# A change to a kernel

A Trainium2 kernel in raw Bass. Each change is traced through the code before it is run; then its result is given, and at the end why.

## The inputs

From the reference program:

~~~python
D_MODEL = 2048
BATCH = 1
SEQ = 256
DEPTH = 2
HEAD_DIM = 128
ATTN_WIDTH = D_MODEL // 2
N_Q_HEADS = ATTN_WIDTH // HEAD_DIM
N_KV_HEADS = max(1, N_Q_HEADS // 4)
GQA_GROUP = N_Q_HEADS // N_KV_HEADS
KV_WIDTH = N_KV_HEADS * HEAD_DIM
WINDOW = 128
BLOCK = 128
GMLP_WIDTH = D_MODEL - ATTN_WIDTH
GMLP_HEAD_DIM = 128
N_GMLP_HEADS = GMLP_WIDTH // GMLP_HEAD_DIM
CHUNK = 128
IN_WIDTH = ATTN_WIDTH + 2 * KV_WIDTH + 2 * GMLP_WIDTH
D_FF = 5632
CONV_WIDTH = 3
ROPE_THETA = 10000.0
EPS = 1e-6
MASK_VALUE = -1e30
DEPTH_2 = 1
CTX_LEN = 256
GRID_W = 64
N_MOD = 6
D_MIX = D_MODEL
HY_W = D_MIX // 2
HY_GROUPS = 8
HY_ORDER = 2
HY_PROJ = (HY_ORDER + 1) * HY_W
HY_CONV = 3
HY_POS_EMB = 33
HY_FILT_H = 64
HY_TARGET = 1e-2
HY_FAST = 0.3
HY_SLOW = 1.5
SSD_W = D_MIX - HY_W
SSD_HEADDIM = 64
SSD_HEADS = SSD_W // SSD_HEADDIM
SSD_GROUPS = 2
SSD_HPG = SSD_HEADS // SSD_GROUPS
SSD_STATE = 128
SSD_CONV = 3
SSD_CHUNK = 128
SSD_XBC = SSD_W + 2 * SSD_GROUPS * SSD_STATE
def setup_inputs(seed=0):
    out = dict(first_inputs(seed))
    for name, value in second_inputs(seed + 1).items():
        if name != "x":
            out[name + "_2"] = value
    return out
def setup_inputs(seed=0):
    import zlib
    import numpy as np
    out = dict(_drawn_inputs(seed))
    spreads = {}
    factors = {'norm1_g': 3.058,
     'q_norm_g': 8.0,
     'k_norm_g': 8.0,
     'sink': 8.0,
     'sgu_ln_g': 8.0,
     'sgu_ln_b': 8.0,
     'b_s': 7.067,
     'attn_out_g': 5.664,
     'sgu_out_g': 5.943,
     'norm2_g': 5.311,
     'conv_b': 8.0,
     'ctx_2': 6.403,
     'c_ctx_2': 8.0,
     'norm1_w_2': 11.172,
     'hy_conv_b_2': 37.171,
     'filt_freq_2': 2.672,
     'hy_norm_w_2': 56.856,
     'ssd_conv_b_2': 64.0,
     'ssd_d_2': 64.0,
     'ssd_norm_w_2': 56.0,
     'norm2_w_2': 11.215}
    for name, (base, spread) in spreads.items():
        noise = np.random.default_rng([zlib.crc32(name.encode()), seed]).standard_normal(out[name].shape)
        drawn = base * np.exp(spread * noise) if base else spread * noise
        out[name] = jnp.asarray(drawn.astype(out[name].dtype))
    for name, factor in factors.items():
        out[name] = (out[name] * factor).astype(out[name].dtype)
    return out
~~~

## The kernel

This version passes the check below. Parts that the changes do not touch are left out, as marked.

~~~python
import math
import numpy as np
D, TOK, TT, P = 2048, 256, 2, 128
KT = D // P
CH = 512
NS = 4
HD, NQ, NKV = 128, 8, 2
DFF = 5632
FT = DFF // P
NPAIR = DFF // CH
EPS = 1e-6
HYW = SSW = 1024
HY_EMB, HY_HID = 33, 64
NH, PH = 16, 64
# ... lines 15 to 20 left out
    pos = np.arange(TOK)
# ... lines 22 to 43 left out
def program(nc, t, out):
# ... lines 45 to 57 left out
    def sbt(name, shape, dtype=F32, at=None):
        return sb(name, shape, dtype, at)[0]
# ... lines 60 to 62 left out
        r, at = sb(f"w_raw{s}", [P, 4, CH])
# ... lines 64 to 66 left out
        r, at = sb(f"w_hi{s}", [P, 4, CH], F32R)
# ... lines 68 to 72 left out
    band, at_band = sb("band_sb", [P, TT, TOK])
# ... lines 74 to 79 left out
    st = lambda n, k: sbt(n, [P, k])
# ... lines 81 to 93 left out
    half_rstd = sbt("half_rstd", [P, 2, TT])
# ... lines 95 to 101 stand in the diff
    in_h, U = sb("in_h", [P, KT, TOK], F32R)
    in_l = sbt("in_l", [P, KT, TOK], F32R)
    ARENA = base[0]
    a = ARENA
    def ar(name, shape, dtype=F32):
        nonlocal a
        r = sbt(name, shape, dtype, a)
        a += 4 * int(np.prod(shape[1:]))
        return r
# ... lines 111 to 115 left out
    gv = ar("gv", [P, TT, 1024])
    gu = ar("gu", [P, TT, 1024])
# ... lines 118 to 124 stand in the diff
    qkT = ar("qkT", [P, 10, TOK])
    gated = sbt("gated", [P, TT, 1024], at=at_qkT)
    at_s0 = a
    s0 = ar("scores0", [P, TT, 4, TOK])
# ... lines 129 to 134 stand in the diff
    rope_t = sbt("rope_t", [P, 2, TT, 4, 64], at=at_pT)
    ln_g = ar("ln_g", [P, 1024])
    ln_b = ar("ln_b", [P, 1024])
    wsT = ar("wsT", [P, 8, P])
    attn_end = a
    ah = sbt("ah", [P, FT, TOK], F32R, at=U)
    a = U + 4 * FT * TOK
    at_a = a
    act = ar("act", [P, FT, TOK])
    al = sbt("al", [P, FT, TOK], F32R, at=at_a)
# ... lines 145 to 152 stand in the diff
    in_f = sbt("in_f", [P, KT, TOK], at=at(16))
    hc_h = sbt("hc_h", [P, KT, TOK], F32R, at(32))
    hc_f = sbt("hc_f", [P, KT, TOK], at=at(48))
# ... lines 156 to 162 stand in the diff
    cvB = [sbt(f"cvB{i}", [P, 4, TOK], at=at(74 + 4 * i)) for i in range(2)]
# ... lines 164 to 214 left out
    w_free = [[sem(f"w_free{s}_{h}") for h in range(2)] for s in range(NS)]
    acc_free = [sem(f"acc_free{p}") for p in range(2)]
# ... lines 217 to 227 left out
    ah_s, al_s = sem("ah_s"), sem("al_s")
# ... lines 229 to 242 left out
    sin_arg, sin_s, filt_s, filtered = sem("sin_arg"), sem("sin_s"), sem("filt_s"), sem("filtered")
# ... lines 244 to 268 stand in the diff
    U_VA, U_F, U_PB, U_VB = 30, 32, 36, 40
    U_AT, U_GT, U_N2, U_UP = 42, 46, 50, 58
# ... lines 271 to 304 stand in the diff
    w_o2 = t["w_o"].rearrange("l r n -> (l r) n")
    w_up2 = t["w_up"].rearrange("l r n -> (l r) n")
    w_dn2 = t["w_down"].rearrange("l r n -> (l r) n")
    w_ada2 = t["w_ada_2"][0]
# ... lines 309 to 313 left out
    DT = 3
    SHARED = 4
    FIRST = [0, 4, 8, 12] + [13 + 5 * c for c in range(8)]
# ... lines 317 to 321 left out
    s_hyb, s_fw = (OUT0 + 2) % NS, (OUT0 + 3) % NS
# ... lines 323 to 329 stand in the diff
    def ring(n, q=0):
        return n % NS, q * 8 + (R2 + n // NS)
# ... lines 332 to 338 left out
    order = ["tab", "tab2"] + [("ctx", i) for i in range(8)] + [("x", i) for i in range(8)]
# ... lines 340 to 348 left out
    UNITS = numbered(order, UL + 2)
# ... lines 350 to 371 left out
    USES = {u: (p, 2 * AL[p] + 1 + i) for p in range(2) for i, u in enumerate(uses[p])}
# ... lines 373 to 392 left out
    def _(sp):
        def piece(src, s, r, n=4):
            for h in range(2):
                ks = slice(2 * h, min(2 * h + 2, n))
                sp.wait_ge(w_free[s][h], r)
                sp.dma_start(raw[s][:, ks], src[:, ks]).then_inc(w_loaded[s][h], 16)
# ... lines 399 to 406 left out
        for l in range(2):
# ... lines 408 to 414 left out
            sp.dma_start(staged[0:88, 1], layer_rows("conv_b", l, 88)).then_inc(staged_in, 16)
# ... lines 416 to 424 stand in the diff
                    ):
                        sp.dma_start(dst, src.rearrange("o (h d) -> o h d", h=2).to_broadcast([P, 2, 64])).then_inc(params, 16)
                    for dst, name, n in ((sink, "sink", NQ), (ln_g, "sgu_ln_g", 1024), (ln_b, "sgu_ln_b", 1024)):
# ... lines 428 to 452 stand in the diff
        sp.wait_ge(t_full[1], unit(1, U_TAB + 1)[1])
# ... lines 454 to 474 left out
        for j, (col, _, _) in enumerate(CHUNKS):
# ... lines 476 to 551 left out
    def _(act_):
        def split_hi(s, r, n=4):
            for h in range(2):
                ks = slice(2 * h, min(2 * h + 2, n))
                act_.wait_ge(w_loaded[s][h], r * 16)
                nc.scalar.activation(hi[s][:, ks], raw[s][:, ks], ACT.Copy).then_inc(w_hi[s][h], 1)
# ... lines 558 to 573 left out
        def x_squares(count, p, c):
            act_.drain()
            act_.wait_ge(acc_free[p], count)
            for i in range(TT):
                square_sum(x_sb[:, i, ds(c * CH, CH)], x_parts[:, i, ds(c, 1)]).then_inc(x_sq, 1)
# ... lines 579 to 591 left out
        for l in range(2):
            act_.wait_ge(t_full[0], unit(l, U_TAB)[1])
            nc.scalar.activation(table[:, 0:T_CB], tb[0][:, 0:T_CB], ACT.Copy)
            nc.scalar.activation(table[:, T_CB:T_CW], tb[0][:, P:P + 88], ACT.Copy).then_inc(t_free[0], 1)
            act_.wait_ge(t_full[1], unit(l, U_TAB)[1])
            nc.scalar.activation(table[:, T_CW:].rearrange("p (k f) -> p k f", k=3),
                                 tb[1][:, 0:3 * P].rearrange("p (k f) -> p k f", k=3)[:, :, 0:88], ACT.Copy).then_inc(t_free[1], 1)
            act_.drain()
            gained_hi(l, U_N1, 0, KT, T_N1)
# ... lines 601 to 609 stand in the diff
                        act_.wait_ge(t_full[b], k)
                        nc.scalar.activation(wsT[:, 4 * i:4 * i + 4].rearrange("p h q -> p (h q)"), tb[b][:], ACT.Copy).then_inc(t_free[b], 1)
                if c == 4:
                    for i in range(TT):
                        b, k = unit(l, U_QKB + i)
                        act_.wait_ge(t_full[b], k)
                        nc.scalar.activation(qkT[:, 4:8, i * P:(i + 1) * P], tb[b][:].rearrange("p (h q) -> p h q", h=4), ACT.Copy).then_inc(t_free[b], 1)
                if c in (5, 6):
                    g = c - 5
                    act_.wait_ge(smax, l * 2 + g + 1)
                    for i in range(TT):
                        for h in range(4):
                            nc.scalar.activation(scores[g][:, i, h], scores[g][:, i, h], ACT.Exp,
# ... lines 623 to 635 stand in the diff
                        act_.wait_ge(t_full[b], k)
                        nc.scalar.activation(qkT[:, 8:10, i * P:(i + 1) * P], tb[b][:, 0:256].rearrange("p (h q) -> p h q", h=2), ACT.Copy).then_inc(t_free[b], 1)
                if c == 5:
                    for i in range(4):
# ... lines 640 to 646 stand in the diff
                        nc.scalar.activation(qk[:, i, 8:10].rearrange("p h d -> p (h d)"), src[:, 0:256], ACT.Copy).then_inc(acc_free[p], 1)
                        nc.scalar.activation(v_sb[:, i], src[:, 256:512], ACT.Copy).then_inc(acc_free[p], 1)
                    elif c < 3:
                        nc.scalar.activation(qk[:, i, 2 * c:2 * c + 4].rearrange("p h d -> p (h d)"), src[:], ACT.Copy).then_inc(acc_free[p], 1)
                    else:
                        dst = gv if c < 5 else gu
                        o = CH * ((c - 3) % 2)
                        nc.scalar.activation(dst[:, i, o:o + CH], src[:], ACT.Gelu_apprx_tanh).then_inc(acc_free[p], 1)
# ... lines 655 to 669 left out
# ... lines 670 to 683 stand in the diff
                for u in range(2):
                    act_.wait_ge(t_full[u], tk)
                    if c == 0 and u == 0:
                        act_.wait_ge(act_s, l * NPAIR + j + 1)
                    for f in range(2 * u, 2 * u + 2):
# ... lines 689 to 702 stand in the diff
                split_up(3)
                split_up(4)
                split_up(5)
                product_done(3)
                for k in range(TT):
                    nc.scalar.activation(y[0][:, k], acc[0][k][:], ACT.Copy).then_inc(acc_free[0], 1)
                split_up(6)
                centre(j, 0)
                split_up(7)
                for u in range(2):
                    act_.wait_ge(t_free[u], tk + 1)
                nc.scalar.activation(cv[0][:], cv[0][:], ACT.Silu).then_inc(silu_s, 1)
                split_up(8)
                split_up(9)
                product_done(7)
# ... lines 718 to 743 stand in the diff
            for h in range(2):
                act_.wait_ge(w_loaded[s][h], r * 16)
                v = (lambda w: dt_view(w, h)) if n == FIRST[DT] else lambda w: w[:, 2 * h:2 * h + 2]
                nc.scalar.activation(v(hi[s]), v(raw[s]), ACT.Copy).then_inc(w_hi[s][h], 1)
# ... lines 748 to 774 left out
        for u, at_, n in (("tab", V_N1, V_CW), ("tab2", V_CW, 108)):
# ... lines 776 to 860 left out
        for name, kt0, col in (("ssd", 8, V_SSD), ("hy", 0, V_HY)):
# ... lines 862 to 908 left out
    def _(dve):
        def split_lo(s, r, n=4):
            for h in range(2):
                ks = slice(2 * h, min(2 * h + 2, n))
                dve.wait_ge(w_hi[s][h], r)
                nc.vector.tensor_tensor(lo[s][:, ks], raw[s][:, ks], hi[s][:, ks].bitcast(F32), ALU.subtract).then_inc(w_lo[s][h], 1)
# ... lines 915 to 924 left out
        def normalise(l, k, sq):
# ... lines 926 to 928 left out
            nc.vector.tensor_scalar(x_ss[:], x_ss[:], 1.0 / D, EPS, ALU.mult, ALU.add).then_inc(stat, 1)
# ... lines 930 to 943 stand in the diff
                nc.vector.tensor_tensor(at, at, acc[p][i][:], ALU.add).then_inc(acc_free[p], 1)
        nc.vector.memset(staged[:], 0.0).then_inc(staged_clear, 1)
        for s in range(NS):
            for h in range(2):
                dve.sem_inc(w_free[s][h], 1)
# ... lines 949 to 955 left out
        def c_sums(dst, src, k0, n):
            for k in range(n):
# ... lines 958 to 962 left out
# ... lines 963 to 974 stand in the diff
                    else:
                        a = nc.vector.scalar_tensor_tensor(ada_sum[v][:], raw[s][:, k], c, ada_sum[v][:], ALU.mult, ALU.add)
            a.then_inc(w_hi[s][half], 1)
            dve.drain().then_inc(w_lo[s][half], 1)
# ... lines 979 to 984 stand in the diff
            gained_lo(l, U_N1, 0, KT, T_N1, 0)
            a0, a1 = l * AL[0] + 1, l * AL[1] + 1
# ... lines 987 to 1037 left out
            def spatial(i):
                for u in range(2):
                    b, k = unit(l, U_F + 2 * i + u)
                    dve.wait_ge(t_full[b], k)
                    nc.vector.tensor_tensor(gated[:, i, u * CH:(u + 1) * CH].rearrange("p (h d) -> p h d", h=4),
# ... lines 1043 to 1050 stand in the diff
                        nc.vector.tensor_tensor(rope_c[:, w], cos[:].unsqueeze(2).to_broadcast([P, TT, 2, 64]),
                                                gqk[:, w].unsqueeze(1).to_broadcast([P, TT, 2, 64]), ALU.mult)
# ... lines 1053 to 1055 left out
                if c == 2:
                    dve.wait_ge(acc_free[1], a1 + 4)
# ... lines 1058 to 1061 left out
                if c == 3:
                    dve.wait_ge(acc_free[0], a0 + 4)
                    head_sums(4, 4, 12, 1.0, HD * EPS).then_inc(stat, 1)
                if c == 6:
                    dve.wait_ge(rstd, l * 7 + 4)
                    for i in range(TT):
                        nc.vector.tensor_scalar(gv[:, i], gv[:, i], ln_mv[:, i, 0:1], ln_rstd[:, i:i + 1], ALU.subtract, ALU.mult)
                    dve.drain()
# ... lines 1070 to 1076 stand in the diff
                    rope(4, 4, 0).then_inc(roped_s, 1)
                if c == 5:
                    dve.wait_ge(rstd, l * 7 + 3)
                    scale_scores(1, 0)
# ... lines 1081 to 1087 stand in the diff
                    dve.drain()
# ... lines 1089 to 1092 left out
                if c == 5:
# ... lines 1094 to 1100 stand in the diff
                if c == 5:
                    maxima(1)
                    dve.wait_ge(acc_free[0], a0 + 6)
                    dve.wait_ge(acc_free[1], a1 + 6)
# ... lines 1105 to 1120 left out
            for m in range(2):
# ... lines 1122 to 1127 left out
                for i in range(TT):
# ... lines 1129 to 1142 stand in the diff
                cid = val(dve, l * (8 * NPAIR) + j * 8)
# ... lines 1144 to 1155 left out
            def finish_pair(j):
                outer_taps(j, 1)
# ... lines 1158 to 1226 stand in the diff
                dve.wait_ge(w_hi[s][h], r)
                v = (lambda w: dt_view(w, h)) if n == FIRST[DT] else lambda w: w[:, 2 * h:2 * h + 2]
                nc.vector.tensor_tensor(v(lo[s]), v(raw[s]), v(hi[s]).bitcast(F32), ALU.subtract).then_inc(w_lo[s][h], 1)
# ... lines 1230 to 1256 left out
        def taps2(n, s):
# ... lines 1258 to 1260 left out
            for u in range(tiles_of((n, s)) // 2):
                b, _ = UNITS["F", n, s, u]
# ... lines 1263 to 1586 left out
    def _(pe):
        def product(p, s, r, ah_, al_, k0, n, ktn):
            for k in range(n):
                kt = k0 + k
                if k % 2 == 0:
                    pe.wait_ge(w_lo[s][k // 2], r)
                for i in range(TT):
                    tok = slice(i * P, (i + 1) * P)
                    nc.tensor.matmul(acc[p][i][:], ah_[:, kt, tok], hi[s][:, k], start=(kt == 0), stop=False)
                    nc.tensor.matmul(acc[p][i][:], ah_[:, kt, tok], lo[s][:, k], start=False, stop=False)
# ... lines 1597 to 1606 stand in the diff
            last.then_inc(ada_post, 1)
# ... lines 1608 to 1629 left out
        for l in range(2):
# ... lines 1631 to 1635 left out
            def inputs_ready(u_end):
                for u in (u_end - 2, u_end - 1):
                    b, k = unit(l, u)
                    pe.wait_ge(t_free[b], k + 1)
# ... lines 1640 to 1670 left out
            inputs_ready(U_N1 + 8)
# ... lines 1672 to 1682 stand in the diff
# ... lines 1683 to 1721 left out
# ... lines 1722 to 1735 stand in the diff
            turn_normed1(l, U_N2)
            def turn_chunk(j, c):
                pe.wait_ge(acc_free[c], l * AL[c] + j * 2 + (reads[c] + 2))
                for u in range(2):
                    pe.wait_ge(t_free[u], l * (UL // 2) + j * 2 + (U_UP // 2 + 2 + c))
                    for f in range(2 * u, 2 * u + 2):
                        for i in range(TT):
# ... lines 1743 to 1752 stand in the diff
                    if n == 0:
# ... lines 1754 to 1760 stand in the diff
                    if n == 4:
                        turn_chunk(j, 0)
            inputs_ready(U_UP)
# ... lines 1764 to 1785 stand in the diff
                pe.wait_ge(w_lo[s][h], r)
                if n == FIRST[DT]:
                    wh, wl, ks = dt_view(hi[s], h), dt_view(lo[s], h), range(KT // 2)
                else:
                    wh, wl, ks = hi[s][:, 2 * h:2 * h + 2], lo[s][:, 2 * h:2 * h + 2], range(2)
# ... lines 1791 to 2081 left out
~~~

## The check

Each version is built for the chip and then run in the instruction-level simulator with its race detector on. The run must end, and the outputs must be finite and agree with the reference within bounds. A version can fail by a data race, a semaphore race, a deadlock, NaN or inf, wrong values, a read of memory that it has not written, or a refusal by the build. The simulator fills memory that was never written with NaN and refuses most reads of bytes that still belong to an earlier tile.

## Change 1, to the kernel above

~~~diff
--- before.py
+++ after.py
@@ -95,7 +95,9 @@
     table2 = sbt("table2", [P, 192])
     scale2 = sbt("scale2", [P, 3, KT])
     c_parts, c_ss, c_rstd = sbt("c_parts", [P, TT, 4]), st("c_ss", TT), st("c_rstd", TT)
-    dt_b, a_log, d_res = st("dt_b", 32), st("a_log", 32), st("d_res", NH)
+    dt_b = sbt("dt_b", [P, 32], at=at_band + 1280)
+    a_log = sbt("a_log", [P, 32], at=at_band + 1408)
+    d_res = sbt("d_res", [P, NH], at=at_band + 1792)
     filt = sbt("filt", [HY_HID, 3])
     not_first = st("not_first_sb", 1)
     ss2, rstd2 = sbt("ss2", [P, 2, 16]), sbt("rstd2", [P, 2, 16])
@@ -118,7 +120,6 @@
     x_diag = sbt("x_diag", [P, TT, P], at=at_gv)
     rope_c = ar("rope_c", [P, 2, TT, 2, 64])
     rope_s = ar("rope_s", [P, 2, TT, 2, 64])
-    gqk = ar("gqk", [P, 2, 2, 64])
     at_roped = a
     roped = ar("roped", [P, TT, 10, HD])
     at_qkT = a
@@ -129,6 +130,7 @@
     scores = [s0, sbt("scores1", [P, TT, 4, TOK], at=at_roped)]
     squares = sbt("squares", [P, TT, 4, HD], at=at_s0)
     ws_raw = sbt("ws_raw", [P, 8, P], at=at_s0)
+    gqk = sbt("gqk", [P, 2, 2, 64], at=at_s0 + 6144)
     junk_attn = sbt("junk_attn", [P, CH], at=at_s0 + 4096)
     at_pT = a
     pT = ar("pT", [P, TT, 4, TT, P])
@@ -145,8 +147,9 @@
     y = [ar(f"y{i}", [P, TT, CH]) for i in range(2)]
     cv = [ar(f"conv{i}", [P, 4, TOK]) for i in range(2)]
     a = max(a, attn_end)
-    at_junk2 = a
-    a += 4 * CH
+    at_sum0 = a
+    at_junk2 = a + 4 * CH
+    a += 8 * CH
     assert a <= nc.sbuf_usable_end, (a, nc.sbuf_usable_end)
     junk = sbt("junk", [P, CH], at=attn_end - 4 * 8 * P)
     at = lambda kb: U + int(kb * 1024)
@@ -156,7 +159,7 @@
     hc_l = sbt("hc_l", [P, KT, TOK], F32R, at(48))
     diag = sbt("diag", [P, 2, TT, P], at=at(64))
     ctx_first = sbt("ctx_first", [P, TT, D], at=at_s0)
-    ada_sum = [sbt("ada_sum0", [P, CH], at=at(108)), sbt("ada_sum1", [P, CH], at=at_junk2)]
+    ada_sum = [sbt("ada_sum0", [P, CH], at=at_sum0), sbt("ada_sum1", [P, CH], at=at_junk2)]
     ada_last = [sbt(f"ada_last{i}", [P, CH], at=at(60 + 2 * i)) for i in range(2)]
     ctx_sb = sbt("ctx_sb", [P, TT, D], at=at(88))
     yB = [sbt(f"yB{i}", [P, TT, CH], at=at(66 + 4 * i)) for i in range(2)]
@@ -244,25 +247,38 @@
     abs_s = sem("abs_s")
     yf_s, conv_s, gdiag_s = sem("yf_s"), sem("conv_s"), sem("gdiag_s")
     hid_hi, hid_sq, final_s = sem("hid_hi"), sem("hid_sq"), sem("final_s")
-    UP_ADA = ((4, 2), (4, 4))
-    UP_ORDER = {
-        2: ["p0", "p1", "p2", "a0", "p3", "p4", "p5", "p6", "a1", "p7"],
-        4: ["p0", "p1", "a0", "p2", "p3", "a1", "p4", "p5", "a2", "p6", "p7", "a3"],
-    }
-    DN_ADA = ((False, True, True, False), (False, True, True, True))
-    DN_ORDER = {
-        False: [f"p{i}" for i in range(12)],
-        True: ["p0", "p1", "a0", "p2", "p3", "p4", "a1", "p5", "p6", "p7", "a2", "p8", "p9", "p10", "a3", "p11"],
-    }
-    R_IN, R_O, R_UP = 0, 7, 11
-    UP_PIECES = [[8 + n for n in UP_ADA[l]] for l in range(2)]
-    R_DN = [R_UP + (UP_PIECES[l][0] + (NPAIR - 1) * UP_PIECES[l][1]) // NS for l in range(2)]
-    DN_R = [[sum(len(DN_ORDER[a]) for a in DN_ADA[l][:c]) // NS for c in range(5)] for l in range(2)]
-    RL = [R_DN[l] + DN_R[l][4] for l in range(2)]
-    LAYER_R = [0, RL[0], RL[0] + RL[1]]
-    ADA_UP = [0, 8]
-    ADA_DN = [ADA_UP[l] + 1 + (NPAIR - 1) * UP_ADA[l][1] // 4 for l in range(2)]
-    assert ADA_DN[0] + sum(DN_ADA[0]) == ADA_UP[1] and ADA_DN[1] + sum(DN_ADA[1]) == 22
+    IN_ORDER = [
+        ["p0", "p1", "a0", "p2", "a1", "p3"], ["p0", "p1", "p2", "a2", "p3"], ["p0", "p1", "p2", "p3"], ["p0", "p1", "p2", "p3"],
+        ["p0", "p1", "p2", "a3", "p3"], ["p0", "p1", "p2", "a4", "p3"], ["p0", "p1", "p2", "a5", "p3"],
+    ]
+    O_ORDER = [["p0", "p1", f"a{6 + c}", "p2", "p3"] for c in range(4)]
+    UP_ORDER = ["p0", "p1", "p2", "a0", "p3", "p4", "p5", "p6", "a1", "p7"]
+    DN_ORDER = [
+        ["p0", "p1", f"a{32 + 3 * c}", "p2", "p3", "p4", f"a{33 + 3 * c}", "p5", "p6", "p7", f"a{34 + 3 * c}", "p8", "p9", "p10"] for c in range(4)
+    ]
+    ADA_LAYER, ADA_SINGLE, ADA_UP = 11, 10, 12
+    ADA_BOTH = 8
+    UP_L = len(UP_ORDER)
+    PRODUCT_AT, ADA_AT, UP_AT, at_ = {}, {}, [], 0
+    for l in range(2):
+        for stage, orders in (("in", IN_ORDER), ("o", O_ORDER), ("up", None), ("dn", DN_ORDER)):
+            if orders is None:
+                UP_AT.append(at_)
+                for n in range(2):
+                    PRODUCT_AT[l, "up", 0, n] = at_ + UP_ORDER.index(f"p{n}")
+                at_ += NPAIR * UP_L
+                continue
+            for c, order in enumerate(orders):
+                for what in order:
+                    if what[0] == "p":
+                        PRODUCT_AT[l, stage, c, int(what[1:])] = at_
+                    else:
+                        ADA_AT[l, int(what[1:])] = at_
+                    at_ += 1
+    RING1 = at_
+    assert RING1 % NS == 0 and 2 * UP_L % NS == 0
+    for n in range(2):
+        PRODUCT_AT[2, "in", 0, n] = RING1 + n
     U_TAB, U_N1, U_WS = 0, 2, 10
     U_QKA, U_QKB = 12, 16
     U_SA, U_SB, U_PA = 18, 22, 26
@@ -271,34 +287,35 @@
     UL = U_UP + 4 * NPAIR
     assert UL % 2 == 0
     AL = [8 + 4 + 2 * NPAIR + 2, 8 + 4 + 2 * NPAIR + 6]
-    DN_SIZES = [4] * 8 + [3] * 4
-    DN_AT = [sum(DN_SIZES[:i]) for i in range(12)]
+    DN = FT // 4
     IN_COLS = [0, 1024, 512, 2560, 3072, 1536, 2048]
     T_N1, T_N2, T_AO, T_GO, T_BS, T_CB, T_CW = 0, 16, 32, 40, 48, 56, 144
     def unit(l, u):
         return u % 2, l * (UL // 2) + u // 2 + 2
-    def rnd(l, r):
-        return LAYER_R[l] + r + 1
-    def up_piece(na, n):
-        return UP_ORDER[na].index(f"p{n}") if n < 8 else 8 + na + (n - 8)
-    def down_piece(ada, i):
-        return DN_ORDER[ada].index(f"p{i}") if i < 12 else len(DN_ORDER[ada]) + (i - 12)
+    def place(pos):
+        return pos % NS, pos // NS + 1
+    def product_place(l, stage, c, n):
+        return place(PRODUCT_AT[l, stage, c, n])
+    def later_place(l, stage, c, n, ahead):
+        count, last = {"in": (4, 7), "o": (4, 4), "dn": (DN, 4)}[stage]
+        c, n = c + (n + ahead) // count, (n + ahead) % count
+        if c == last:
+            l, stage, c = {"in": (l, "o", 0), "o": (l, "up", 0), "dn": (l + 1, "in", 0)}[stage]
+        return product_place(l, stage, c, n)
+    def up_place(off, rb, what):
+        pos = off + (UP_ORDER.index(what) if what in UP_ORDER else UP_L + UP_ORDER.index(f"p{int(what[1:]) - 8}"))
+        return pos % NS, rb + pos // NS
     def val(engine, v):
         return v if isinstance(v, int) else engine.snap(v)
     def up_iterations(engine, l, pair):
-        n0, n1 = UP_PIECES[l]
-        pair(0, None, rnd(l, R_UP), 0, UP_ADA[l][0], ADA_UP[l], 0, None)
+        pair(0, None, UP_AT[l] % NS, UP_AT[l] // NS + 1, l * ADA_LAYER + ADA_SINGLE // 4, 2, None)
+        at0 = UP_AT[l] + UP_L
         with engine.Fori(0, (NPAIR - 1) // 2) as jj:
             j = engine.snap(jj * 2 + 1)
-            rb = engine.snap(jj * (2 * n1 // NS) + (rnd(l, R_UP) + n0 // NS))
-            if UP_ADA[l][1] == 2:
-                i = engine.snap(jj + (ADA_UP[l] + 1))
-                pair(j, engine.snap(jj * 2), rb, 0, 2, i, 0, engine.snap(jj + ADA_UP[l]))
-                pair(engine.snap(jj * 2 + 2), j, rb, n1, 2, i, 2, None)
-            else:
-                i = engine.snap(jj * 2 + (ADA_UP[l] + 1))
-                pair(j, engine.snap(jj * 2), rb, 0, 4, i, 0, engine.snap(jj * 2 + ADA_UP[l]))
-                pair(engine.snap(jj * 2 + 2), j, rb, n1, 4, engine.snap(jj * 2 + (ADA_UP[l] + 2)), 0, i)
+            rb = engine.snap(jj * (2 * UP_L // NS) + (at0 // NS + 1))
+            i = engine.snap(jj + (l * ADA_LAYER + ADA_UP // 4))
+            pair(j, engine.snap(jj * 2), at0 % NS, rb, i, 0, engine.snap(jj + (l * ADA_LAYER + ADA_UP // 4 - 1)))
+            pair(engine.snap(jj * 2 + 2), j, at0 % NS + UP_L, rb, i, 2, None)
     def rows(w, r0, n, c0, width=CH):
         return w[ds(r0, n * P), ds(c0, width)].rearrange("(k p) n -> p k n", p=P)
     w_in2 = t["w_in"].rearrange("l r n -> (l r) n")
@@ -323,7 +340,7 @@
     hy_b = sbt("hy_b", [P, 2, HYW], at=at_raw[s_hyb])
     fw3 = [sbt(f"fw3_{o}", [HY_HID, 2 * HYW], at=(at_raw, at_hi)[o][s_fw]) for o in range(2)]
     idft = sbt("idft_sb", [P, 2, TT, TOK], at=at_hi[s_hyb])
-    R2 = rnd(2, 0)
+    R2 = RING1 // NS + 1
     ADA2 = {FIRST[j] + 2: (22 + (j - SHARED) // 4, (j - SHARED) % 4) for j in range(SHARED, 12)}
     def pieces_of(j):
         return [(FIRST[j] + i, q) for i, q in enumerate([0] if j == DT else range(4) if j < SHARED else (0, 1, None, 2, 3))]
@@ -416,9 +433,15 @@
             for k in range(3):
                 src = t["conv_w"].rearrange("l k n -> (l k) n")[ds(l * 3 + k, 1)].rearrange("o (r p) -> (o r) p", p=P)
                 sp.dma_start(staged[0:88, 2 + k], src).then_inc(staged_in, 16)
+            def ada_load(a):
+                piece(rows(w_ada2, a % 4 * CH, 4, (l * ADA_LAYER + a // 4) * CH), *place(ADA_AT[l, a]))
             for c, col in enumerate(IN_COLS):
-                for s in range(NS):
-                    piece(rows(w_in2, l * D + s * CH, 4, col), s, rnd(l, R_IN + c))
+                for what in IN_ORDER[c]:
+                    n = int(what[1:])
+                    if what[0] == "p":
+                        piece(rows(w_in2, l * D + n * CH, 4, col), *product_place(l, "in", c, n))
+                    else:
+                        ada_load(n)
                 if c == 0:
                     for dst, src in (
                         (gqk[:, 0], t["q_norm_g"][ds(l, 1)]), (gqk[:, 1], t["k_norm_g"][ds(l, 1)]),
@@ -428,25 +451,28 @@
                         sp.dma_start(dst[:], t[name][ds(l, 1)].to_broadcast([P, n])).then_inc(params, 16)
                     sp.wait_ge(x_sq, 16)
                     sp.dma_start(ws_raw[:], t["w_s"][ds(l, 1)].rearrange("o h p q -> p (o h) q")).then_inc(params, 16)
-            with sp.Fori(0, 4) as c:
-                for s in range(NS):
-                    piece(rows(w_o2, l * D + s * CH, 4, c * CH), s, rnd(l, R_O) + c)
-            def load_pair(j, _, rb, off, na, i, q0, __):
-                for pos, what in enumerate(UP_ORDER[na]):
-                    n, s, r = int(what[1]), (off + pos) % NS, rb + (off + pos) // NS
+            for c in range(4):
+                for what in O_ORDER[c]:
+                    n = int(what[1:])
                     if what[0] == "p":
-                        piece(rows(w_up2, l * D + n % 4 * CH, 4, j * CH + n // 4 * DFF), s, r)
+                        piece(rows(w_o2, l * D + n * CH, 4, c * CH), *product_place(l, "o", c, n))
                     else:
-                        piece(rows(w_ada2, (q0 + n) * CH, 4, i * CH), s, r)
+                        ada_load(n)
+            def load_pair(j, _, off, rb, i, q0, __):
+                for what in UP_ORDER:
+                    n = int(what[1:])
+                    if what[0] == "p":
+                        piece(rows(w_up2, l * D + n % 4 * CH, 4, j * CH + n // 4 * DFF), *up_place(off, rb, what))
+                    else:
+                        piece(rows(w_ada2, (q0 + n) * CH, 4, i * CH), *up_place(off, rb, what))
             up_iterations(sp, l, load_pair)
             for c in range(4):
-                ada = DN_ADA[l][c]
-                for pos, what in enumerate(DN_ORDER[ada]):
-                    n, s, r = int(what[1:]), pos % NS, rnd(l, R_DN[l] + DN_R[l][c]) + pos // NS
+                for what in DN_ORDER[c]:
+                    n = int(what[1:])
                     if what[0] == "p":
-                        piece(rows(w_dn2, l * DFF + DN_AT[n] * P, DN_SIZES[n], c * CH), s, r, DN_SIZES[n])
+                        piece(rows(w_dn2, l * DFF + n * CH, 4, c * CH), *product_place(l, "dn", c, n))
                     else:
-                        piece(rows(w_ada2, n * CH, 4, (ADA_DN[l] + sum(DN_ADA[l][:c])) * CH), s, r)
+                        ada_load(n)
         sp.wait_ge(act_s, 2 * NPAIR + 1)
         sp.dma_start(ctx_sb[:], t["ctx_2"][0].rearrange("(t p) d -> p t d", p=P)).then_inc(ctx_in, 16)
         sp.wait_ge(t_full[0], unit(1, U_TAB)[1])
@@ -601,9 +627,8 @@
             a0 = l * AL[0] + 1
             for c in range(7):
                 p = c % 2
-                r = rnd(l, R_IN + c)
-                split_hi(2, r)
-                split_hi(3, r)
+                split_hi(*later_place(l, "in", c, 0, 2))
+                split_hi(*later_place(l, "in", c, 1, 2))
                 if c == 1:
                     for i in range(2):
                         b, k = unit(l, U_WS + i)
@@ -623,13 +648,13 @@
                                                  bias=neg_max[:, g, i, h:h + 1], accum_out=sums[:, g, i, h:h + 1])
                     nc.scalar.activation(sink_exp[:, g], sink_less[:, g], ACT.Exp)
                     act_.drain().then_inc(expd, 1)
-                split_hi(0, r + 1)
+                split_hi(*later_place(l, "in", c, 2, 2))
                 if c == 3:
                     for i in range(TT):
                         b, k = unit(l, U_QKA + i)
                         act_.wait_ge(t_full[b], k)
                         nc.scalar.activation(qkT[:, 0:4, i * P:(i + 1) * P], tb[b][:].rearrange("p (h q) -> p h q", h=4), ACT.Copy).then_inc(t_free[b], 1)
-                split_hi(1, r + 1)
+                split_hi(*later_place(l, "in", c, 3, 2))
                 if c == 3:
                     for i in range(TT):
                         b, k = unit(l, U_QKA + 2 + i)
@@ -640,7 +665,8 @@
                         b, k = unit(l, U_PA + i)
                         act_.wait_ge(t_full[b], k)
                         nc.scalar.activation(pT[:, i // 2, 2 * (i % 2):2 * (i % 2) + 2].rearrange("p h k q -> p (h k q)"), tb[b][:], ACT.Copy).then_inc(t_free[b], 1)
-                act_.wait_ge(w_free[3][1], r + 1)
+                sl, r = product_place(l, "in", c, 3)
+                act_.wait_ge(w_free[sl][1], r + 1)
                 for i in range(TT):
                     src = acc[p][i]
                     if c == 1:
@@ -670,14 +696,10 @@
             act_.drain().then_inc(half_sq, 1)
             gained_hi(l, U_AT, 0, 8, T_AO)
             gained_hi(l, U_GT, 8, 8, T_GO)
-            with act_.Fori(0, 2) as cp:
-                for q in range(2):
-                    r = act_.snap(cp * 2 + rnd(l, R_O + q))
-                    split_hi(2, r)
-                    split_hi(3, r)
-                    split_hi(0, r + 1)
-                    split_hi(1, r + 1)
-                    x_squares(l * AL[q] + cp * 2 + (1 + 8 + 2), q, cp * 2 + q)
+            for c in range(4):
+                for n in range(4):
+                    split_hi(*later_place(l, "o", c, n, 2))
+                x_squares(l * AL[c % 2] + c // 2 * 2 + (1 + 8 + 2), c % 2, c)
             gained_hi(l, U_N2, 0, KT, T_N2)
             def centre(j, c):
                 tk = l * (UL // 2) + j * 2 + (U_UP // 2 + 2 + c)
@@ -689,14 +711,13 @@
                         at = j * 4 + (44 * c + f)
                         nc.scalar.activation(cv[c][:, f], tb[u][:, (f % 2) * TOK:(f % 2 + 1) * TOK], ACT.Identity,
                                              scale=table[:, ds(at + (T_CW + 88), 1)], bias=table[:, ds(at + T_CB, 1)]).then_inc(conv_id, 1)
-            def up_pair(j, before, rb, off, na, i, q0, total):
+            def up_pair(j, before, off, rb, i, q0, total):
                 tk = val(act_, l * (UL // 2) + j * 2 + (U_UP // 2 + 2))
                 def split_up(n):
-                    pos = off + up_piece(na, n)
-                    split_hi(pos % NS, rb + pos // NS)
+                    split_hi(*up_place(off, rb, f"p{n}"))
                 def product_done(n):
-                    pos = off + up_piece(na, n)
-                    act_.wait_ge(w_free[pos % NS][1], rb + (pos // NS + 1))
+                    sl, r = up_place(off, rb, f"p{n}")
+                    act_.wait_ge(w_free[sl][1], r + 1)
                 split_up(2)
                 if before is not None:
                     centre(before, 1)
@@ -718,26 +739,20 @@
                 for k in range(TT):
                     nc.scalar.activation(y[1][:, k], acc[1][k][:], ACT.Copy).then_inc(acc_free[1], 1)
             up_iterations(act_, l, up_pair)
-            def split_down(c, i):
-                pos = down_piece(DN_ADA[l][c], i)
-                split_hi(pos % NS, rnd(l, R_DN[l] + DN_R[l][c]) + pos // NS, (DN_SIZES + [4, 4])[i])
-            for i in range(12):
-                k, n = DN_AT[i], DN_SIZES[i]
+            for i in range(DN):
+                ks = slice(4 * i, 4 * i + 4)
                 if i == 1:
                     centre(NPAIR - 1, 1)
                 if i == 0:
                     act_.wait_ge(act_s, l * NPAIR + NPAIR)
-                if k + n > FT - 4 and DN_AT[i - 1] + DN_SIZES[i - 1] <= FT - 4:
+                if i == DN - 1:
                     act_.wait_ge(act_s, l * NPAIR + NPAIR + 1)
-                nc.scalar.activation(ah[:, k:k + n], act[:, k:k + n], ACT.Copy).then_inc(ah_s, 1)
-                if i < 10:
-                    split_down(0, i + 2)
-            split_down(0, 12)
-            split_down(0, 13)
+                nc.scalar.activation(ah[:, ks], act[:, ks], ACT.Copy).then_inc(ah_s, 1)
+                split_hi(*later_place(l, "dn", 0, i, 2))
             x_squares(l * AL[0] + (1 + 8 + 4 + 2 * NPAIR + 2), 0, 0)
             for c in range(1, 4):
-                for i in range(2, 14):
-                    split_down(c, i)
+                for i in range(DN):
+                    split_hi(*later_place(l, "dn", c, i, 2))
                 x_squares(l * AL[1] + c * 2 + (1 + 8 + 4 + 2 * NPAIR), 1, c)
         def split_hi2(n, q=0):
             s, r = ring(n, q)
@@ -930,14 +945,14 @@
             dve.wait_ge(rstd, l * 7 + k)
             for i in range(TT):
                 nc.vector.tensor_scalar(x_diag[:, i], ident[:], x_rstd[:, i:i + 1], None, ALU.mult).then_inc(xn_ready, 1)
-        def modulate(l, i):
+        def modulate(i, both):
             dve.wait_ge(ada_post, i + 1)
-            if l == 0:
+            if both:
                 nc.vector.tensor_tensor(mod[:, ds(i * 4, 4)], side[0][:, 0:8].rearrange("p (f c) -> p f c", c=2),
                                         b_ada[:, ds(i * 4, 4)].unsqueeze(2).to_broadcast([P, 4, 2]), ALU.add).then_inc(ada_mod, 1)
             else:
                 nc.vector.tensor_tensor(mod[:, ds(i * 4, 4), 0], side[0][:, 0:4], b_ada[:, ds(i * 4, 4)], ALU.add).then_inc(ada_mod, 1)
-        def add_to_x(r, s, p, c):
+        def add_to_x(s, r, p, c):
             dve.wait_ge(w_free[s][1], r + 1)
             for i in range(TT):
                 at = x_sb[:, i, ds(c * CH, CH)]
@@ -963,12 +978,12 @@
                 if k < n - 1:
                     dve.drain()
             return a
-        def ada_half(l, s, r, q, half):
+        def ada_half(s, r, q, half, vectors):
             for k in range(2 * half, 2 * half + 2):
                 dve.drain()
                 if k == 2 * half:
                     dve.wait_ge(w_loaded[s][half], r * 16)
-                for v in range(2 - l):
+                for v in range(vectors):
                     c = silu_c[:, v, 4 * q + k:4 * q + k + 1]
                     if 4 * q + k == 0:
                         a = nc.vector.tensor_scalar(ada_sum[v][:], raw[s][:, k], c, None, ALU.mult)
@@ -979,6 +994,11 @@
             dve.sem_inc(w_free[s][half], 1)
             if (q, half) == (3, 1):
                 dve.sem_inc(ada_sums, 1)
+        def ada(l, a, half):
+            i, q = l * ADA_LAYER + a // 4, a % 4
+            if (q, half) == (0, 0) and i > 0:
+                modulate(i - 1, i - 1 < ADA_BOTH)
+            ada_half(*place(ADA_AT[l, a]), q, half, 2 if i < ADA_BOTH else 1)
         dve.wait_ge(consts, 64)
         for l in range(2):
             normalise(l, 1, l * 24 + 8)
@@ -1043,8 +1063,9 @@
                                             tb[b][:].rearrange("p (h d) -> p h d", h=4),
                                             table[:, T_BS + 4 * u:T_BS + 4 * u + 4].unsqueeze(2).to_broadcast([P, 4, HD]), ALU.add).then_inc(t_free[b], 1)
             for c in range(7):
-                r = rnd(l, R_IN + c)
-                split_lo(2, r)
+                split_lo(*later_place(l, "in", c, 0, 2))
+                if c == 0:
+                    ada(l, 0, 0)
                 if c == 1:
                     dve.wait_ge(params, l * 96 + 96)
                     for w in range(2):
@@ -1070,7 +1091,13 @@
                     nc.vector.tensor_tensor(gv[:], gv[:], ln_g[:].unsqueeze(1).to_broadcast([P, TT, 1024]), ALU.mult)
                     dve.drain()
                     nc.vector.tensor_tensor(gv[:], gv[:], ln_b[:].unsqueeze(1).to_broadcast([P, TT, 1024]), ALU.add).then_inc(vn_s, 1)
-                split_lo(3, r)
+                if c == 0:
+                    ada(l, 0, 1)
+                split_lo(*later_place(l, "in", c, 1, 2))
+                if c == 0:
+                    ada(l, 1, 0)
+                if c in (1, 4, 5, 6):
+                    ada(l, {1: 2, 4: 3, 5: 4, 6: 5}[c], 0)
                 if c == 2:
                     rope(0, 4, 0).then_inc(roped_s, 1)
                 if c == 3:
@@ -1081,7 +1108,11 @@
                 if c == 6:
                     denominators(0)
                     attended(0)
-                split_lo(0, r + 1)
+                if c == 0:
+                    ada(l, 1, 1)
+                split_lo(*later_place(l, "in", c, 2, 2))
+                if c in (1, 4, 5, 6):
+                    ada(l, {1: 2, 4: 3, 5: 4, 6: 5}[c], 1)
                 if c == 2:
                     dve.wait_ge(rstd, l * 7 + 2)
                     nc.vector.tensor_tensor(qk[:, :, 8:10], qk[:, :, 8:10], k_rstd.unsqueeze(3).to_broadcast([P, TT, 2, HD]), ALU.mult)
@@ -1094,7 +1125,7 @@
                     scale_scores(1, 1)
                 if c == 6:
                     spatial(0)
-                split_lo(1, r + 1)
+                split_lo(*later_place(l, "in", c, 3, 2))
                 if c == 4:
                     scale_scores(0, 1)
                     maxima(0)
@@ -1129,14 +1160,12 @@
                     nc.vector.tensor_scalar(src[:, i], src[:, i], half_rstd[:, m, i:i + 1], None, ALU.mult).then_inc(half_s, 1)
             gained_lo(l, U_AT, 0, 8, T_AO, 16)
             gained_lo(l, U_GT, 8, 8, T_GO, 24)
-            with dve.Fori(0, 2) as cp:
-                for q in range(2):
-                    r = dve.snap(cp * 2 + rnd(l, R_O + q))
-                    split_lo(2, r)
-                    split_lo(3, r)
-                    split_lo(0, r + 1)
-                    split_lo(1, r + 1)
-                    add_to_x(r, 3, q, cp * 2 + q)
+            for c in range(4):
+                for n in range(4):
+                    split_lo(*later_place(l, "o", c, n, 2))
+                    if n in (1, 2):
+                        ada(l, 6 + c, n - 1)
+                add_to_x(*product_place(l, "o", c, 3), c % 2, c)
             normalise(l, 7, l * 16 + 24)
             gained_lo(l, U_N2, 0, KT, T_N2, 32)
             def outer_taps(j, c):
@@ -1158,69 +1187,47 @@
                 dve.drain()
                 dve.wait_ge(silu_s, l * NPAIR + j + 1)
                 nc.vector.tensor_tensor(act[:, ds(j * 4, 4)], cv[0][:], cv[1][:], ALU.mult).then_inc(act_s, 1)
-            def up_pair(j, before, rb, off, na, i, q0, total):
+            def up_pair(j, before, off, rb, i, q0, total):
                 def split_up(n):
-                    pos = off + up_piece(na, n)
-                    split_lo(pos % NS, rb + pos // NS)
-                def ada(m, half):
-                    pos = off + UP_ORDER[na].index(f"a{m}")
-                    ada_half(l, pos % NS, rb + pos // NS, q0 + m, half)
+                    split_lo(*up_place(off, rb, f"p{n}"))
+                def ada_up(m, half):
+                    if total is not None and (m, half) == (0, 0):
+                        modulate(total, l == 0)
+                    ada_half(*up_place(off, rb, f"a{m}"), q0 + m, half, 2 - l)
                 split_up(2)
                 if before is not None:
                     finish_pair(before)
-                if total is not None:
-                    modulate(l, total)
-                ada(0, 0)
+                ada_up(0, 0)
                 split_up(3)
-                ada(0, 1)
+                ada_up(0, 1)
                 split_up(4)
-                if na == 4:
-                    ada(1, 0)
                 split_up(5)
-                if na == 4:
-                    ada(1, 1)
                 split_up(6)
                 outer_taps(j, 0)
-                ada(na // 2, 0)
+                ada_up(1, 0)
                 split_up(7)
-                ada(na // 2, 1)
-                if na == 4:
-                    split_up(8)
-                    ada(3, 0)
-                    split_up(9)
-                    ada(3, 1)
-                else:
-                    split_up(8)
-                    split_up(9)
+                ada_up(1, 1)
+                split_up(8)
+                split_up(9)
             up_iterations(dve, l, up_pair)
-            def split_down(c, i):
-                pos = down_piece(DN_ADA[l][c], i)
-                split_lo(pos % NS, rnd(l, R_DN[l] + DN_R[l][c]) + pos // NS, (DN_SIZES + [4, 4])[i])
-            for i in range(12):
-                k, n = DN_AT[i], DN_SIZES[i]
-                dve.wait_ge(ah_s, l * 12 + i + 1)
-                nc.vector.tensor_tensor(al[:, k:k + n], act[:, k:k + n], ah[:, k:k + n].bitcast(F32), ALU.subtract).then_inc(al_s, 1)
+            for i in range(DN):
+                ks = slice(4 * i, 4 * i + 4)
+                dve.wait_ge(ah_s, l * DN + i + 1)
+                nc.vector.tensor_tensor(al[:, ks], act[:, ks], ah[:, ks].bitcast(F32), ALU.subtract).then_inc(al_s, 1)
                 if i == 1:
                     finish_pair(NPAIR - 1)
-                    modulate(l, ADA_DN[l] - 1)
-                if i < 10:
-                    split_down(0, i + 2)
-            split_down(0, 12)
-            split_down(0, 13)
-            add_to_x(rnd(l, R_DN[l] + 2), 3, 0, 0)
+                split_lo(*later_place(l, "dn", 0, i, 2))
+                if i in (1, 2, 4, 5, 7, 8):
+                    ada(l, 32 + (i - 1) // 3, (i - 1) % 3)
+            add_to_x(*product_place(l, "dn", 0, DN - 1), 0, 0)
             for c in range(1, 4):
-                r = rnd(l, R_DN[l] + DN_R[l][c])
-                for i in range(2, 14):
-                    if i == 13:
-                        if DN_ADA[l][c]:
-                            modulate(l, ADA_DN[l] + sum(DN_ADA[l][:c]))
-                        add_to_x(r + DN_R[l][c + 1] - DN_R[l][c] - 1, 3, 1, c)
-                    split_down(c, i)
-                    if DN_ADA[l][c] and i in (2, 5, 8, 11):
-                        m = (i - 2) // 3
-                        pos = DN_ORDER[True].index(f"a{m}")
-                        for half in range(2):
-                            ada_half(l, pos % NS, r + pos // NS, m, half)
+                for i in range(DN):
+                    if i == DN - 1:
+                        add_to_x(*product_place(l, "dn", c, DN - 1), 1, c)
+                    split_lo(*later_place(l, "dn", c, i, 2))
+                    if i in (1, 2, 4, 5, 7, 8):
+                        ada(l, 32 + 3 * c + (i - 1) // 3, (i - 1) % 3)
+        modulate(2 * ADA_LAYER - 1, False)
         def split_lo2(n):
             s, r = ring(n)
             for h in range(2):
@@ -1597,10 +1604,10 @@
                     last = nc.tensor.matmul(acc[p][i][:], al_[:, kt, tok], hi[s][:, k], start=False, stop=(kt == ktn - 1))
                 if k % 2 == 1 or k == n - 1:
                     last.then_inc(w_free[s][k // 2], 1)
-        def ada_total(l, i):
+        def ada_total(i, both):
             pe.wait_ge(ada_mod, i + 1)
             pe.wait_ge(ada_sums, i + 1)
-            n = 2 - l
+            n = 2 if both else 1
             for f in range(4):
                 for c in range(n):
                     last = nc.tensor.matmul(side[0][:, n * f + c:n * f + c + 1], ada_sum[c][:, f * P:(f + 1) * P], one[:], start=True, stop=True)
@@ -1672,11 +1679,12 @@
             reads = [1, 1]
             for c in range(7):
                 p = c % 2
-                r = rnd(l, R_IN + c)
                 pe.wait_ge(acc_free[p], l * AL[p] + reads[p])
                 reads[p] += 4 if c == 1 else 2
                 for s in range(NS):
-                    product(p, s, r, in_h, in_l, 4 * s, 4, KT)
+                    product(p, *product_place(l, "in", c, s), in_h, in_l, 4 * s, 4, KT)
+                    if (c, s) == (5, 0):
+                        ada_total(l * ADA_LAYER, l == 0)
                     if (c, s) == (1, 0):
                         pe.wait_ge(params, l * 96 + 96)
                         for i in range(2):
@@ -1722,14 +1730,15 @@
             turn_features(l, U_AT, attn, 8)
             pe.wait_ge(half_s, l * 4 + 4)
             turn_features(l, U_GT, gated, 8)
-            with pe.Fori(0, 2) as cp:
-                for q in range(2):
-                    r = pe.snap(cp * 2 + rnd(l, R_O + q))
-                    if q == 0:
-                        inputs_ready(U_GT + 4)
-                    pe.wait_ge(acc_free[q], l * AL[q] + cp * 2 + reads[q])
-                    for s in range(NS):
-                        product(q, s, r, in_h, in_l, 4 * s, 4, KT)
+            for c in range(4):
+                q = c % 2
+                if c == 0:
+                    inputs_ready(U_GT + 4)
+                pe.wait_ge(acc_free[q], l * AL[q] + c // 2 * 2 + reads[q])
+                for s in range(4):
+                    product(q, *product_place(l, "o", c, s), in_h, in_l, 4 * s, 4, KT)
+                    if (c, s) == (2, 0):
+                        ada_total(l * ADA_LAYER + 1, l == 0)
             reads[0] += 4
             reads[1] += 4
             pe.wait_ge(xn_ready, l * 4 + 4)
@@ -1743,10 +1752,9 @@
                             at = (f % 2) * TOK + i * P
                             last = nc.tensor.transpose(tb[u][:, at:at + P], y[c][:, i, f * P:(f + 1) * P], ident[:])
                     last.then_inc(t_full[u], 1)
-            def up_pair(j, before, rb, off, na, i, q0, total):
+            def up_pair(j, before, off, rb, i, q0, total):
                 def up_product(n):
-                    pos = off + up_piece(na, n)
-                    product(n // 4, pos % NS, rb + pos // NS, in_h, in_l, 4 * (n % 4), 4, KT)
+                    product(n // 4, *up_place(off, rb, f"p{n}"), in_h, in_l, 4 * (n % 4), 4, KT)
                 pe.wait_ge(acc_free[0], l * AL[0] + j * 2 + reads[0])
                 for n in range(4):
                     up_product(n)
@@ -1754,7 +1762,7 @@
                         if before is not None:
                             turn_chunk(before, 1)
                         if total is not None:
-                            ada_total(l, total)
+                            ada_total(total, l == 0)
                 pe.wait_ge(acc_free[1], l * AL[1] + j * 2 + reads[1])
                 for n in range(4, 8):
                     up_product(n)
@@ -1764,22 +1772,21 @@
             up_iterations(pe, l, up_pair)
             pe.wait_ge(acc_free[0], l * AL[0] + reads[0] + 2 * NPAIR)
             def down_product(p, c, i):
-                pos = down_piece(DN_ADA[l][c], i)
-                product(p, pos % NS, rnd(l, R_DN[l] + DN_R[l][c]) + pos // NS, ah, al, DN_AT[i], DN_SIZES[i], FT)
-            for i in range(12):
-                pe.wait_ge(al_s, l * 12 + i + 1)
+                product(p, *product_place(l, "dn", c, i), ah, al, 4 * i, 4, FT)
+            for i in range(DN):
+                pe.wait_ge(al_s, l * DN + i + 1)
                 down_product(0, 0, i)
                 if i == 0:
                     turn_chunk(NPAIR - 1, 1)
-                    ada_total(l, ADA_DN[l] - 1)
+                    ada_total(l * ADA_LAYER + 7, l == 0)
             reads[0] += 2 * NPAIR
             reads[1] += 2 * NPAIR
             for c in range(1, 4):
                 pe.wait_ge(acc_free[1], l * AL[1] + c * 2 + (reads[1] - 2))
-                for i in range(12):
+                for i in range(DN):
                     down_product(1, c, i)
-                    if i == 10 and DN_ADA[l][c]:
-                        ada_total(l, ADA_DN[l] + sum(DN_ADA[l][:c]))
+                    if (c, i) in ((1, 5), (2, 7), (3, DN - 1)):
+                        ada_total(l * ADA_LAYER + 7 + c, False)
         def product2(n, k0, streams, q=0, first=0, final=KT - 1):
             s, r = ring(n, q)
             for h in range(2):
~~~

### Trace

1. Hunks in order.
- Tiles: `dt_b`, `a_log`, `d_res` go into `band_sb` at +1280, +1408, +1792. `gqk` goes to `at_s0 + 6144`. `ada_sum0` gets its own 2048 bytes, and `at_junk2` follows it.
- Tables: `IN_ORDER`, `O_ORDER`, `UP_ORDER`, `DN_ORDER` and the position maps replace the `R_*` round sums. Down pieces become 11 of 4.
- SP, ACT, DVE, PE: slots and rounds come from `place`. Ada pieces spread into the in, o and all down stages. The o `Fori` loops are unrolled. `modulate`, `ada_total` and `ada_half` take new arguments. `ah_s`/`al_s` count 11 a layer.

2. Ring arithmetic. The in stage has 6+5+4+4+5+5+5 = 34 positions, o 20, up 11*10 = 110, down 4*14 = 56, sum 220. RING1 = 440, a multiple of 4, so `R2` = 111. FT = 44 = 11*4 covers the down rows.

3. Does `up_place` match absolute positions? Layer 0 has UP_AT 54: off 2, rb 14. Index 0 gives slot 2, round 14, and `place(54)` gives (2, 14). Then at0 = 64 gives off 0, rb 17+5jj. Its second pair at off 10 gives slot 2, round rb+2, and place(74) = (2, 19) agrees. Layer 1: 274 gives (2, 69), then 284 gives rb 72. `p8`, `p9` land on the next pair's p0, p1, or after j=10 on down p0, p1, which also come first. `later_place` crosses in→o→up and dn→(l+1), including (2,"in",0,n) = 440+n. All engines name the same places.

4. Ada indices. In and o use a0..a9. The first pair has i = l*11+2, q0 = 2: a10, a11. Then jj = 0..4 gives i = 3..7, and down takes a32..a43 for i = 8..10. That is 22 groups. Columns end at 11264 of 12288. Two vectors are used for i<8: layer 0's pairs pass `2 - l` = 2 and its down stage passes 1. PE uses `l == 0` through i = 7 and False after, and `modulate` agrees with it each time. The final `modulate(2 * ADA_LAYER - 1, False)` is i = 21, so `ada_mod` ends where it used to.

5. Can in c=0 deadlock? Positions: p0 0, p1 1, a0 2, p2 3, a1 4, p3 5. DVE does p2, a0 both halves, p3, a1 both halves, next p0 (position 6, a0's slot) and next p1 (position 7). p3 in slot 1 needs only PE's p1. c=1: DVE splits p3 (10) before a2 (9); 10 needs slot 2 from position 6, a product PE finishes alone. No cycle.

6. The first total. a3 finishes at c=4, so `ada_sums` is 1. DVE at c=5 calls `ada(l,4,0)`, whose `modulate(0)` needs `ada_post` 1, from PE at (5,0). That product's lo halves were split by DVE in c=4, and PE calls `ada_total` right after product (5,0). A cycle would need PE to wait, before that point, for a `t_free` of the scores that DVE frees only in `scale_scores(1, 0)`, which follows `ada(l,4,0)`. PE's score blocks are left out; nothing printed shows such a wait.

7. The o stage: a at x+2, p3 at x+4, next p0 x+5, next p1 x+6 in a's slot. DVE finishes a at n=2 and splits next p1 at n=3. At c=2 `modulate(1)` needs PE's (2,0) total, behind `acc_free[0]` from c=0's `add_to_x` and lo halves split in c=1. It closes.

8. The up stage: a0 is index 3, and p6 (index 7) is split after both halves. a1 is index 8; p7 (index 9) needs p4's slot only. `total` = l*11+2+jj follows the last finished group.

9. The down stage. c=0: PE totals i=7 after p0; DVE modulates it at i=1. c=1: a35 ends at i=2, a36 at i=4 modulates 8, and PE totals after p5. p5 was split at i=3, its position 7 needs p2's slot, and a36 at position 6 needs a35's, already free. c=2: a39 ends at i=5, a40 at i=7 waits for PE's (2,7); p7 was split at i=5. c=3 totals 10 after p10, consumed at layer 1's a0 or after the loop. `add_to_x` at i=10 waits for p10, split at i=8.

10. ACT's `i == DN - 1` copies act 40:44, the last pair's, behind the `act_s` wait. `finish_pair(NPAIR - 1)` at DVE i=1 needs `centre` at ACT i=1 and PE's `turn_chunk` after product 0. Both come.

11. Shared slot semaphores: do ACT and DVE both increment `w_hi[s][h]` unordered? `ada_half` waits `w_loaded` for its round, which SP issues after `w_free` for that round. The previous user is finished, so increments are serial. ada_sum is rewritten only after `modulate`, which waits for PE's reads through `ada_post`.

12. `gqk`: 1024 bytes at s0+6144..7168. squares and ws_raw end at 4096, junk_attn at 6144. DVE reads gqk at c=1 and scores0 comes later. `ctx_first` spans s0..+16384, and the gqk DMA is issued before `sp.wait_ge(x_sq, 16)`. Does it race layer 0's context squares? SP has first issued positions 4 and 5 with rounds 2, so `w_free[0]` must hold PE's product p0. That needs `in_h`, written by ACT after `act_.drain()`. x_sq 9..16 appear to be the context squares, whose lines, apparently ahead of the loop, are left out. If they are there, the drain orders them.

13. gqk in layer 1: the bytes fall near y[0], or al. Positions 220..223 wait for 216..219, among them p8, p9, p10 of down c=3. The Trainium skill states that matmuls complete in program order, so all earlier PE reads of y and al are done.

14. `dt_b` 1280..1408, `a_log` 1408..1536, `d_res` 1792..1856 fit in the 2048-byte band and do not meet each other. Their loads, the band's last reads and its other overlays are left out. Loads before layer 1's masking would spoil the mask; no printed line shows that.

15. Space: +2048 for ada_sum0, -1024 if attn_end is the maximum, about -320 for the small tiles. The total cannot be formed. ada_sum0 at the arena end may meet an unseen late tile, but the old one at 108 KiB would have been hit by ln/wsT loads, so the move fits the longer lifetime. `side[0]` and `silu_c` in the attention stage also rest on unseen lines.

16. No printed line yields a fault. The riskiest new access is the gqk DMA over ctx_first, closed by SP's round-2 `w_free` waits and ACT's drain. Remaining risks are the band overlay and the score blocks around (5,0), both unseen. The expectation is that the version runs through with right values.

Verdict before the run: it passes the check (chance of passing: 72 in 100).

### Result

The version passed the check. It also gave the right result on a Trainium2 chip.

## Why change 1 passed

A near version deadlocked:

~~~text
DeadlockException: Deadlock detected!
simulate(): machine quiescent with 35 timeline(s) still parked — deadlock:
  core 0 I-12742: parked on SemWait { wait: SyncWait { sync_type: semaphore, id: 165, ant_name: Some("al_s"), wait_mode: sem_ge_imm, wait_value: Some(5), wait_reg: None }, receive_overhead_ns: 12 }
  core 0 I-2542: parked on SemWait { wait: SyncWait { sync_type: semaphore, id: 146, ant_name: Some("stat"), wait_mode: sem_ge_imm, wait_value: Some(8), wait_reg: None }, receive_overhead_ns: 35 }
[cut]
~~~

From that version to this one:

~~~diff
--- before.py
+++ after.py
@@ -1218,6 +1218,6 @@
                     finish_pair(NPAIR - 1)
                 split_lo(*later_place(l, "dn", 0, i, 2))
-                if i in (4, 5, 6, 7, 8, 9):
-                    ada(l, 32 + (i - 4) // 2, i % 2)
+                if i in (1, 2, 4, 5, 7, 8):
+                    ada(l, 32 + (i - 1) // 3, (i - 1) % 3)
             add_to_x(*product_place(l, "dn", 0, DN - 1), 0, 0)
             for c in range(1, 4):
~~~

The tightest place is the first down chunk. Layer 0's down stage starts at position 164, slot 0. In `DN_ORDER` `a32` is index 2, `a33` index 6 (the same slot 2) and `p5` index 7. SP issues loads in order, so `p5` is loaded only after `a33`, whose `sp.wait_ge(w_free[s][h], r)` needs `a32` freed by DVE's `ada_half`.

DVE splits `p5` at i = 3, in `split_lo(*later_place(l, "dn", 0, i, 2))`. `if i in (1, 2, 4, 5, 7, 8):` runs `a32`'s two halves at i = 1 and 2, before that split. Likewise `a33` ends at i = 5, before `p8` (index 11, behind `a34` at 10) is split at i = 6. `a34` ends at i = 8, before the next chunk's `p0` is split at i = 9.

The near version first ran `a32` at i = 4. DVE at i = 3 then waits for `p5`, SP for `a32`'s slot, and `a32` stands behind that wait on DVE. DVE had raised `al_s` to 4, and the message shows a wait for 5: PE's `pe.wait_ge(al_s, l * DN + i + 1)` at i = 4, layer 0. The DVE and SP waits are in the cut part, so their identity is a reading of the code. The rule comes from the code.

The trace in hindsight. The forecast was right. Step 9 is nearest the real risk: for chunk 1 it orders a35, a36 and the split of `p5`. For chunk 0, where the near version hung, it checks only the total and `modulate`, never that `a32` ends before the split at i = 3.

Recounted, its numbers hold: 34 + 20 + 110 + 56 = 220, `R2` = 111, positions 217 to 219 for the last three down pieces. 

Steps 6, 12, 14 and 15 rested on left-out lines: the score blocks, context squares, band loads and `side[0]`; the reason given for moving `ada_sum0` was a guess. The pass settles for the simulator that none of these breaks this version; the chip gave the right result too.

To carry over. When extra pieces join a ring that one queue loads in order, check in every chunk that the consumer frees each extra piece before it waits for any piece loaded behind that slot's next user, not only for that piece's own slot.
